# A change to a kernel

A Trainium2 kernel in raw Bass. Each change is traced through the code before it is run; then its result is given, and at the end why.

## The inputs

From the reference program:

~~~python
D_MODEL = 1024
BATCH = 1
SEQ = 512
DEPTH = 1
D_MIX = D_MODEL
A_WIDTH = D_MIX // 4
A_GROUPS = 4
A_GROUP_DIM = A_WIDTH // A_GROUPS
A_CHUNK = 128
B_WIDTH = D_MIX // 4
B_EXPAND = 64
B_HEADS = B_WIDTH // B_EXPAND
B_KDIM = B_EXPAND
B_VDIM = B_WIDTH // B_HEADS
B_FDIM = B_HEADS * B_KDIM
B_CHUNK = 128
C_WIDTH = D_MIX - A_WIDTH - B_WIDTH
C_HEAD_DIM = 64
C_HEADS = C_WIDTH // C_HEAD_DIM
C_BLOCK = 128
COL_WIDTHS = (A_WIDTH, A_WIDTH, A_WIDTH,
              B_FDIM, B_FDIM, B_WIDTH, B_WIDTH,
              C_WIDTH, C_WIDTH, C_WIDTH, C_WIDTH, C_HEADS)
D_IN = 3 * A_WIDTH + 2 * B_FDIM + 2 * B_WIDTH + 4 * C_WIDTH + C_HEADS
NORM_EPS = 1e-6
F_FLOOR = 1e-30
DEPTH_2 = 2
GRID_W = 64
BLOCK_Q = 128
EPS = 1e-6
N_BRANCH = 4
A_HEADS = 4
A_DH = 128
A_WIDTH_2 = A_HEADS * A_DH
A_CONV = 3
B_HEADS_2 = 8
B_KV = 2
B_DH = 64
B_WIDTH_2 = B_HEADS_2 * B_DH
ROPE_THETA = 10000.0
C_HEADS_2 = 8
C_DH = 64
C_WIDTH_2 = C_HEADS_2 * C_DH
C_WIN_R = 8
C_WIN_C = 16
D_HEADS = 4
def setup_inputs(seed=0):
    out = dict(first_inputs(seed))
    for name, value in second_inputs(seed + 1).items():
        if name != "x":
            out[name + "_2"] = value
    return out
def setup_inputs(seed=0):
    import zlib
    import numpy as np
    out = dict(_drawn_inputs(seed))
    spreads = {}
    factors = {'gmlp_ln_g': 8.0,
     'gmlp_ln_b': 8.0,
     'gmlp_b_s': 2.868,
     'hgrn_onorm_g': 3.458,
     'a_norm_g_2': 6.76,
     'b_qnorm_g_2': 8.0,
     'b_knorm_g_2': 8.0,
     'c_rpb_2': 51.767,
     'd_lambda_k1_2': 3.116,
     'd_subln_g_2': 4.403,
     'norm2_g_2': 2.961,
     'final_g_2': 8.186}
    for name, (base, spread) in spreads.items():
        noise = np.random.default_rng([zlib.crc32(name.encode()), seed]).standard_normal(out[name].shape)
        drawn = base * np.exp(spread * noise) if base else spread * noise
        out[name] = jnp.asarray(drawn.astype(out[name].dtype))
    for name, factor in factors.items():
        out[name] = (out[name] * factor).astype(out[name].dtype)
    return out
~~~

## The kernel

This version passes the check below. Parts that the changes do not touch are left out, as marked.

~~~python
from contextlib import ExitStack
import numpy as np
import concourse.bass as bass
from concourse import mybir
F32 = mybir.dt.float32
F32R = mybir.dt.float32r
BF16 = mybir.dt.bfloat16
U32 = mybir.dt.uint32
ACT = mybir.ActivationFunctionType
ALU = mybir.AluOpType
AX = mybir.AxisListType.X
P = 128
SEQ = 512
NT = SEQ // P
# ... lines 15 to 22 left out
DH = 64
SCALE = DH ** -0.5
HEADS = 8
# ... lines 26 to 44 left out
RPB_LEN = HEADS * RPB_HEAD
# ... lines 46 to 82 left out
def block2_dense(l):
# ... lines 84 to 87 left out
    for b in range(4):
        for half in range(2):
            out[f"G{b}{half}"] = Block(f"G{b}{half}", w, 0, KD, COL2["GL"] + 1024 * b + 512 * half, 512, "feat")
            out[f"U{b}{half}"] = Block(f"U{b}{half}", f"w_up_{'abcd'[b]}_2:{l}", 0, 4, 512 * half, 512, "feat", "y")
    for half in range(2):
        out[f"O{half}"] = Block(f"O{half}", f"w_out_2:{l}", 0, KD, 512 * half, 512, "tok", by_tile=half == 1)
    for f, n in enumerate(FFN_COLS):
# ... lines 95 to 97 left out
        for half in range(2):
            out[f"FD{f}{half}"] = Block(f"FD{f}{half}", f"w_ffn_down_2:{l}", FFN_COL0[f], n // P, 512 * half,
                                        512, "tok", "y", by_tile=half == 1 and f == len(FFN_COLS) - 1)
# ... lines 101 to 111 left out
def dense_plan():
# ... lines 113 to 118 left out
    for b in blocks:
        b.first_unit = len(units)
        b.nth = list(used)
# ... lines 122 to 139 left out
        self.seen = {}
    def __call__(self, name, more=1):
        self.seen[name] = self.seen.get(name, 0) + more
# ... lines 143 to 145 left out
def fox_items():
    return [dict(kind="fox", h=h, t=t, comp=0, kmax=(t + 1) * P, head=h, q=(h // 2, h % 2), k=(h // 2, h % 2),
                 v=(h * DH, DH), y=h * DH) for h in range(HEADS) for t in range(NT)]
def gqa_items():
    return [dict(kind="gqa", h=h, t=t, comp=0, kmax=SEQ, head=h, q=(h // 2, h % 2), k=(h // 4, h % 2),
                 v=((h // 4) * DH, DH), y=h * DH) for h in range(HEADS) for t in range(NT)]
def nat_items():
    return [dict(kind="nat", h=h, t=t, comp=0, kmax=NAT_KEYS, key0=GRID_R * NAT_C0[t], head=h, q=(h // 2, h % 2),
                 k=(h // 2, h % 2), v=(h * DH, DH), y=h * DH) for h in range(HEADS) for t in range(NT)]
# ... lines 155 to 162 left out
def row_groups(items):
    return [(it["q"], it["k"]) for it in items[::NT]]
def keeps_k(items, g):
    rows = row_groups(items)
# ... lines 167 to 199 left out
SCAN_ORDER = list(SCAN_VALUES.values())
def lambda_init(l):
    return 0.8 - 0.6 * float(np.exp(-0.3 * l))
def build(nc, a, out):
    blocks, units = dense_plan()
    by_name = {}
    for i, b in enumerate(blocks):
# ... lines 207 to 209 left out
    with ctx:
# ... lines 211 to 237 left out
        at = [0]
# ... lines 239 to 242 left out
        g_norm = [cols(KD) for _ in range(1 + 2 * DEPTH)]
        g_conv = [cols(24) for _ in range(DEPTH)]
        g_bias = [cols(2) for _ in range(DEPTH)]
        g_anorm = [cols(4) for _ in range(DEPTH)]
        g_sub = [cols(1) for _ in range(DEPTH)]
        g_q = [cols(DH) for _ in range(DEPTH)]
        g_k = [cols(DH) for _ in range(DEPTH)]
        lam = [cols(1) for _ in range(DEPTH)]
# ... lines 251 to 259 left out
        sg, sg0, both_ms, both_bias, rstd1 = (cols(NT) for _ in range(5))
        nm = cols(8)
        lsum = cols(8)
        lsum0 = cols(2 * NT)
        rs = cols(4)
        weight1 = cols(2)
        onorm = cols(DH)
        st32 = cols(32)
        st32b = cols(32)
        st32c = cols(32)
        wcol = cols(NT * 8)
        mcol = cols(NT * 8)
        hden = cols(4)
        one_col = cols(1)
        st40 = cols(40)
        ebl = cols(8)
        def view(t, off, shape):
            n = int(np.prod(shape))
            v = t[:, off:off + n]
            if len(shape) == 1:
                return v
            names = "abcd"[:len(shape)]
            kw = {names[i]: shape[i] for i in range(len(shape))}
            return v.rearrange("p (" + " ".join(names) + ") -> p " + " ".join(names), **kw)
        xn = merged
        gflat = gbuf[:, :, :].rearrange("p t d -> p (t d)")
        yflat = ytok[:, :, :].rearrange("p t d -> p (t d)")
        tflat = tab[:, :]
        nat_tables = [[tab[:, NAT_KEYS * (3 * i + j):NAT_KEYS * (3 * i + j + 1)] for j in range(3)] for i in range(2)]
        alibi_tables = [tab[:, TABW * i:TABW * (i + 1)] for i in range(2)]
        bias_rows = [tab[:, BIAS0 + BIAS_W * i:BIAS0 + BIAS_W * (i + 1)] for i in range(2)]
        sflat = sbufS[:, 0:2, :].rearrange("p t d -> p (t d)")
        ptflat = sbufPT[:, :, :].rearrange("p t d -> p (t d)")
        mflat = merged[:, :, :].rearrange("p t d -> p (t d)")
        q1, k1, v1 = view(set1, 0, (4, SEQ)), view(set1, 2048, (4, SEQ)), view(set1, 4096, (NT, SEQ))
        v1a = view(set1, 4096, (NT, 4, P + 1))
        q2, k2, v2 = view(set2, 0, (4, SEQ)), view(set2, 2048, (4, SEQ)), view(set2, 4096, (NT, SEQ))
        k2b = view(set2, 2048, (2, SEQ))
        v2b = view(set2, 3072, (NT, P))
        qraw = view(gflat, 0, (NT, SEQ))
        kraw = view(gflat, 2048, (NT, P))
        gate_tok = view(gflat, 3072, (NT, P))
        qs, ks, bb = view(set1, 0, (2, SEQ)), view(set1, 1024, (2, SEQ)), view(set1, 2048, (2, SEQ))
        vi, uu, vv = view(set1, 3072, (NT, 256)), view(set1, 4096, (NT, 256)), view(set1, 5120, (NT, 256))
        ssc = view(yflat, 0, (4, NT, P))
        cube, gelu_tanh = view(set1, 0, (2, SEQ)), view(set1, 1024, (2, SEQ))
        o_flat, o_squared, v_squared = set1[:, 2048:3072], set1[:, 3072:4096], set1[:, 0:1024]
        v_rows = nc.dram_tensor("v_rows", (SEQ, SEQ), F32, kind="Internal").ap()
        bank = [ctx.enter_context(nc.psum_tensor(f"bank{i}", [P, SEQ], F32)) for i in range(8)]
        SC, TP, PV = 4, 6, 7
        scaled = [gflat[:, 1024 * i:1024 * i + 1024] for i in range(2)]
        decay = set1[:, 4096:5120]
        ke, qe = view(gflat, 0, (2, SEQ)), view(gflat, 2048, (2, SEQ))
        keT = view(gflat, 1024, (3, 2, P))
        states = view(gflat, 3072, (3, 2, DH))
        row_i, row_f, row_w, row_m = (yflat[0:GATE_ROWS, 512 * i:512 * i + 512] for i in range(4))
        q_split, k_twice, k_low = ([t[:, j, :] for t in (yH, yL)] for j in range(3))
        row_b = gflat[0:GATE_ROWS, 2560:3072]
        cq_t, sq_t, ck_t, sk_t = (view(tflat, 256 * i, (NT, DH)) for i in range(4))
        rope_c, rope_s = gflat[:, 3072:3584], gflat[:, 3584:4096]
        pmat = view(mflat, 0, (2, 4, SEQ))
        gained = view(gflat, 0, (NT, SEQ))
        final_g = gflat[:, 0:D]
        first_p = view(set1, 0, (2 * NT, SEQ))
        squared = view(set1, 4096, (4 * NT, P))
        names = """
            x_tile0 x_tile1 x_tile2 x_tile3 ident_norm consts masks_ready landed0 landed1 landed2 w_hi w_lo groups free0 free1 free2 free3 free4 free5
            act_step dve_step gp_step
            one_set half_ready norm_sq norm_ms norm_sd rstd_ready gained_ready xn_ready xn2_ready tp_done tp_hi tp_free
            left_ready right_ready
            sc_done hi_done split_done k_low_done mx_done ex_done pt_done ptev pv_done y_done
            tab_dma0 tab_dma1 bias_dma0 bias_dma1 table_ready mask_dma v_out v_moved mb_done e_done qk_done p_done o_done hh_done
            sq_ready ms_ready sd_ready conv_done conv_tanh merged_ready merged_hi merged_lo qk_ready row_abs row_log rows_ready pad_zero logits_done rowt_done rowt_read mcol_ready
# ... lines 333 to 339 stand in the diff
        free = [S[f"free{j}"] for j in range(GATE_BANK + 1)]
        block = ctx.enter_context(nc.Block())
        def wsrc(b, k0, kn):
            name, _, l = b.weight.partition(":")
            w = a[name]
            w = w[int(l) if l else 0]
            return [w[b.row0 + k0 * P:b.row0 + (k0 + kn) * P, c:c + m].rearrange("(k p) n -> p k n", p=P)
                    for c, m in b.parts]
        def raw_view(u):
            b, k0, kn, _ = units[u]
            return wraw[:, u % RAW_SLOTS, 0:kn * b.cols].rearrange("p (k n) -> p k n", k=kn)
        landed_at, parts_seen = [], [0] * RAW_SLOTS
        for u, (b, _, _, _) in enumerate(units):
            parts_seen[u % RAW_SLOTS] += len(b.parts)
            landed_at.append(16 * parts_seen[u % RAW_SLOTS])
        def w_views(u):
            b, k0, kn, _ = units[u]
            width = P if b.gates else b.cols
            return [w[:, u % W_SLOTS, 0:kn * width].rearrange("p (k n) -> p k n", k=kn) for w in (wH, wL)]
        def gate_parts(u):
            return [(0, units[u][0].cols, 0)]
        fox_side = side_groups([by_name[(0, "UV")], by_name[(0, "AZ")]], done=1, idle=FOX_IDLE)
        uv_last, az_last = ([s for s, g in enumerate(fox_side) if g and g[0].name == name and g[1] == 3]
                            for name in ("UV", "AZ"))
        uv_end = uv_last[-1]
        def bcast_rows(name_ap, n):
            return bass.AP(tensor=name_ap.tensor, offset=name_ap.offset, ap=[[0, P], [1, n]])
        def small_loads():
            out = [(gflat[:, 3072:3200], a["causal"]), (gflat[:, 3200:3328], a["anti"]),
                   (rope[:, :, :, :], a["rope"]),
                   (lbt, a["lbT"]), (bf_col[0:8, :], a["fox_bT"]), (bs_t, a["bsT"])]
            out.append((onorm, bcast_rows(a["hgrn_onorm_g"][0], DH)))
            for l in range(DEPTH):
                out += [(g_norm[1 + 2 * l], a["norm1_gT"][l]), (g_norm[2 + 2 * l], a["norm2_gT"][l]),
                        (g_conv[l], a["convT"][l]), (g_bias[l][0:GATE_ROWS, :], a["gate_biasT"][l]),
                        (g_anorm[l], a["a_normT"][l]), (g_sub[l], a["sublnT"][l]),
                        (g_q[l], bcast_rows(a["b_qnorm_g_2"][l], DH)), (g_k[l], bcast_rows(a["b_knorm_g_2"][l], DH))]
                for i, n in enumerate(("d_lambda_q1_2", "d_lambda_k1_2", "d_lambda_q2_2", "d_lambda_k2_2")):
                    out.append((gflat[:, (4 * l + i) * DH:(4 * l + i + 1) * DH], bcast_rows(a[n][l], DH)))
            out.append((view(tflat, 0, (LEVELS + 1, P)), a["level_masks"]))
            return out
        loads = small_loads()
        CONSTS = 16 * len(loads)
        @block.sync
        def _(sp):
            n = Count()
            for t in range(NT):
                sp.dma_start(x[:, t, :], a["x"][0, t * P:(t + 1) * P, :]).then_inc(S[f"x_tile{t}"], 16)
            def weight(u):
                b, k0, kn, _ = units[u]
                if u >= RAW_SLOTS:
                    sp.wait_ge(S["w_lo"], u - RAW_SLOTS + 1)
                at_col = 0
                for piece, (_, width) in zip(wsrc(b, k0, kn), b.parts):
                    sp.dma_start(raw_view(u)[:, :, at_col:at_col + width], piece).then_inc(landed[u % RAW_SLOTS], 16)
                    at_col += width
            for u in range(RAW_SLOTS):
                weight(u)
            for dst, src in loads:
                sp.dma_start(dst, src).then_inc(S["consts"], 16)
            for u in range(RAW_SLOTS, len(units)):
                weight(u)
            for t in range(NT):
                last = t == NT - 1
                if not last:
                    sp.wait_ge(S["left_ready"], t + 1)
                sp.wait_ge(S["right_ready"], t + 1)
                cols_t = slice(SEQ if last else 0, D)
                sp.dma_start(out[0, t * P:(t + 1) * P, cols_t], x[:, t, cols_t]).then_inc(S["out_done"], 16)
            sp.wait_ge(S["out_done"], 16 * (NT + 1))
        @block.gpsimd
        def _(pool):
            def zeros(after):
                if after:
                    pool.wait_ge(S["groups"], after.groups_end)
                pool.memset(k_low[0][DH:P, :].bitcast(F32), 0.0)
                pool.memset(k_low[1][0:DH, :].bitcast(F32), 0.0).then_inc(S["low_zero"], 1)
            pool.dma_start(ident[:, :], a["ident"]).then_inc(S["ident_norm"], 16)
            pool.dma_start(g_norm[0], a["norm_gT"]).then_inc(S["ident_norm"], 16)
            pool.memset(one_col, 1.0).then_inc(S["one_set"], 1)
            pool.wait_ge(S["one_set"], 1)
            zeros(None)
            for j, t in enumerate((0, 1, 3)):
                src = bass.AP(tensor=a["nat_mask"].tensor, offset=16 * t * DH + DH - WIN_C - NAT_C0[t],
                              ap=[[DH, 16], [0, GRID_R], [1, WIN_C]])
                pool.dma_start(nat_mask[:, j, :], src).then_inc(S["mask_dma"], 16)
            pool.wait_ge(S["lvl_done"], 4 * LEVELS)
            pool.dma_start(view(gflat, 0, (4, P)), a["w_sT"]).then_inc(S["gp_step"], 16)
            for i, name in enumerate(("gmlp_ln_g", "gmlp_ln_b")):
# ... lines 429 to 439 stand in the diff
                gqa0 = 32 + 96 * l
                nat0, diff0 = gqa0 + 32, gqa0 + 64
                def zero_halves(after):
                    zeros(by_name[(l + 1, after)])
                zero_halves("U01")
                cv = by_name[(l + 1, "CV")]
                for t in range(NT):
                    pool.wait_ge(free[t], cv.nth[t] + 1)
                pool.dma_start(v_rows.rearrange("(t p) n -> p t n", p=P), v1).then_inc(S["v_out"], 16)
                pool.wait_ge(S["v_out"], 16 * (l + 1))
                for j in range(7):
                    src = bass.AP(tensor=v_rows.tensor, offset=8 * j * SEQ,
                                  ap=[[SEQ, 16], [GRID_C * SEQ, GRID_R], [1, SEQ]])
                    pool.dma_start((v2 if j % 2 else v1)[:, j // 2, :], src).then_inc(S["v_moved"], 16)
                pool.wait_ge(S["mx_done"], gqa0 + 1)
                for h in range(HEADS):
                    if h == 2:
                        zero_halves("U11")
                    if h >= 2:
                        pool.wait_ge(S["table_ready"], HEADS * l + h - 1)
                    off = l * (RPB_LEN + 2 * RPB_PAD) + RPB_PAD + RPB_LEN - 1 - RPB_HEAD * h - 14 * 31 - 46
                    src = bass.AP(tensor=a["rpb_rev"].tensor, offset=off, ap=[[1, 16], [31, GRID_R], [1, BIAS_W]])
                    pool.dma_start(bias_rows[h % 2], src).then_inc(S[f"bias_dma{h % 2}"], 16)
                for h in range(4):
                    if h == 2:
                        zero_halves("U21")
                    pool.wait_ge(S["mx_done"], nat0 + 32 if h < 2 else diff0 + 12 + 4 * (h - 2))
                    pool.dma_start(alibi_tables[h % 2], a["alibi"][h]).then_inc(S[f"tab_dma{h % 2}"], 16)
            pool.wait_ge(S["groups"], by_name[(DEPTH, "O0")].groups_end)
            pool.dma_start(final_g, bcast_rows(a["final_g_2"], D)).then_inc(S["gp_step"], 16)
        @block.tensor
        def _(pe):
            n = Count()
            unit = [0]
            def group(b, i, t, chunk=None, hidden=None):
                u = b.first_unit + i
                _, k0, kn, _ = units[u]
                if t == 0:
                    pe.wait_ge(S["w_lo"], u + 1)
                if i == 0 and b.nth[b.bank0 + t]:
                    pe.wait_ge(free[b.bank0 + t], b.nth[b.bank0 + t])
                H, L = (hH, hL) if b.src == "h" else (yH, yL)
                vh, vl = w_views(u)
                for kk in range(kn):
                    k = k0 + kk
                    if hidden is not None and t == 0:
                        pe.wait_ge(S["hid_ready"], hidden + k + 1)
                    for j in (0, 1, 2) if chunk is None else (0, 2, 1):
                        if chunk is not None and j < 2:
                            pe.wait_ge(S["tp_free" if j else "tp_hi"], chunk[j] + kk + 1)
                        act_part = (H, L, H)[j]
                        w_part = (vh, vh, vl)[j]
                        first = i == 0 and kk == 0 and j == 0
                        last = i == len(b.units) - 1 and kk == kn - 1 and j == 2
                        if b.orient == "tok":
                            mm = pe.matmul(bank[t][:, 0:b.cols], act_part[:, k, t * P:(t + 1) * P], w_part[:, kk, :],
                                           start=first, stop=last)
                        else:
                            mm = pe.matmul(bank[b.bank0 + t][:, :], w_part[:, kk, t * P:(t + 1) * P], act_part[:, k, :],
                                           start=first, stop=last)
                mm.then_inc(S["groups"], 1)
            def dense(l, name, fresh=0, between=None, start=0, stop=None, each=None, hidden=None,
                      by_chunk=None, gated=None):
                b = by_name[(l, name)]
                chunk = n.at("tp") - fresh + sum(kn for _, kn in b.units[:start])
                if b.by_tile:
                    stop = len(b.units) - 2
                for i, (_, kn) in list(enumerate(b.units))[start:stop]:
                    chunk += kn
                    if fresh and not (by_chunk and i == 0):
# ... lines 510 to 585 left out
            def softmax(items, v, side):
# ... lines 587 to 591 left out
                pe.wait_ge(S["low_zero"], n("low_zero"))
                for s in range(max(len(items) + 3, len(side))):
                    if s < len(items):
# ... lines 595 to 602 left out
                        if s % NT == 0:
                            pe.wait_ge(S["split_done"], n("split_done"))
                            if kind == "fox" and s >= 2 * NT:
                                pe.wait_ge(S["k_low_done"], s // NT - 1)
# ... lines 607 to 610 left out
                        if kind == "fox":
                            pe.matmul(dst[:, 0:kmax], row_sel[0:SPLIT_ROWS, it["h"]:it["h"] + 1].to_broadcast(
# ... lines 613 to 618 left out
                    if 2 <= s < len(items) + 2 and weighs(items[s - 2]):
                        it, y = items[s - 2], nth_y[s - 2]
                        if kind == "diff":
                            pe.wait_ge(S["a_ready"], n("a_ready"))
# ... lines 623 to 649 left out
            def mlstm(l, side):
                i0 = 32 * l
                for s in range(36):
                    if s < 32:
# ... lines 654 to 657 left out
                        pe.matmul(bank[TP][:, lo:hi], row_sel[0:SPLIT_ROWS, row:row + 1].to_broadcast([SPLIT_ROWS, P]),
# ... lines 659 to 734 left out
            def gmlp():
                pe.wait_ge(S["vn_ready"], 1)
                pe.wait_ge(S["tp_free"], n.at("tp"))
                for g in range(4):
                    mm = pe.matmul(bank[TP + g // 2][:, (g % 2) * 256:(g % 2) * 256 + 256],
                                   gflat[:, g * P:(g + 1) * P], vv[:, :, g * DH:(g + 1) * DH], start=True, stop=True)
                    mm.then_inc(S["mix_done"], 1)
# ... lines 742 to 753 left out
            softmax(fox_items(), v2, fox_side)
# ... lines 755 to 762 left out
            for l in range(DEPTH):
# ... lines 764 to 776 left out
                def row_columns(i):
                    if i == 0:
                        pe.wait_ge(S["rows_ready"], l + 1)
                        for t in range(NT):
                            for w, row in enumerate((row_w, row_m)):
# ... lines 782 to 839 left out
        def _(act):
# ... lines 841 to 845 left out
            def split(u):
                if u >= len(units):
                    return
                b, k0, kn, _ = units[u]
# ... lines 850 to 863 left out
            def dense(l, name, evac=None, between=None, start=0, stop=None):
                b = by_name[(l, name)]
                for i in list(range(len(b.units)))[start:stop]:
# ... lines 867 to 927 left out
            def gates(side, s):
                if s < len(side) and side[s]:
# ... lines 930 to 932 left out
                    if i == 3 and b.name[0] == "G":
                        half = int(b.name[2])
                        ready(b, t)
                        A(gbuf[:, t, half * SEQ:(half + 1) * SEQ], bank[t][:, :], ACT.Tanh, scale=0.5).then_inc(
                            free[t], 1)
            def second_k(items, g, k):
                ki, half = row_groups(items)[g][1]
                A(k_twice[g % 2][DH:P, :], k[DH * half:DH * half + DH, ki, :], ACT.Copy).then_inc(S["hi_done"], 1)
            def split_rows(items, g, q, k, blocks=(), after=None):
# ... lines 942 to 944 left out
                (qi, half), (ki, _) = row_groups(items)[g]
                r = slice(DH * half, DH * half + DH)
# ... lines 947 to 952 left out
                if not keeps_k(items, g):
                    A(k_twice[g % 2][0:DH, :], k[r, ki, :], ACT.Copy)
                    if items[0]["kind"] == "fox" and g >= 2:
                        return
                    ins = A(k_twice[g % 2][DH:P, :], k[r, ki, :], ACT.Copy)
# ... lines 958 to 963 left out
            def softmax(items, side, q=None, k=None, extra=None):
# ... lines 965 to 967 left out
                for s in range(max(len(items) + 5, len(side))):
# ... lines 969 to 999 left out
                    if kind == "diff" and 5 <= s < len(items) + 5 and weighs(items[s - 5]):
# ... lines 1001 to 1003 left out
                        A(squared[:, c, :], ytok[:, it["t"], it["y"]:it["y"] + P], ACT.Square,
                          accum_out=st32[:, c:c + 1]).then_inc(S["y_squared"], 1)
# ... lines 1006 to 1019 left out
            def lambdas(i):
                if i == 1:
                    act.wait_ge(S["lam_dot"], 1)
                    A(lam_tmp, lam_tmp, ACT.Exp).then_inc(S["lam_exp"], 1)
# ... lines 1024 to 1065 left out
            for g in range(2):
                split_rows(fox_items(), g, q2, k2, [by_name[(0, name)] for name in ("CQ", "CK")], by_name[(0, "CK")])
            for m in range(NT):
                act.wait_ge(S["ho_done"], m + 1)
                for half in range(2):
                    A(o_flat[:, m * 256:(m + 1) * 256].rearrange("p (g h d) -> p g h d", g=2, h=2)[:, :, half, :],
                      bank[SC + 2 * (m % 2) + half][:, 0:2 * DH].rearrange("p (g d) -> p g d", g=2),
# ... lines 1073 to 1080 left out
            def gated_mlp(s):
# ... lines 1082 to 1097 left out
                elif s == uv_end + 6:
                    act.wait_ge(S["ms_ready"], n("ms_ready", 2))
                    A(v_squared, vv, ACT.Square).then_inc(S["sq_ready"], 1)
                    n("sq_ready", 2)
                elif s == uv_end + 11:
                    act.wait_ge(S["ms_ready"], n("ms_ready"))
                    A(st32, st32, ACT.Sqrt).then_inc(S["sd_ready"], 1)
            softmax(fox_items(), fox_side, q2, k2, gated_mlp)
# ... lines 1106 to 1135 left out
            for l in range(DEPTH):
# ... lines 1137 to 1188 left out
                def av_between(i):
# ... lines 1190 to 1195 left out
                    elif i == 2:
# ... lines 1197 to 1199 left out
                        for g in range(2):
                            for half in range(2):
                                ins = A(k2b[64 * half:64 * half + 64, g, :],
                                        bank[SC + c % TR_BANKS][64 * g:64 * g + 64, :], ACT.Copy)
                                if (g, half) != (1, 1):
# ... lines 1205 to 1267 left out
                def gated_hi(half):
                    def between(i):
                        if i == 0:
                            for t in range(NT):
                                act.wait_ge(S["merged_ready"], n("merged_ready"))
                                A(hH[:, NT * half + t, :], merged[:, t, half * SEQ:(half + 1) * SEQ], ACT.Copy,
# ... lines 1274 to 1278 left out
                def left_out(t):
# ... lines 1280 to 1282 left out
                    if t == NT - 1:
                        act.wait_ge(S["left_ready"], NT)
                        act.dma_start(out[0, t * P:(t + 1) * P, 0:SEQ], x[:, t, 0:SEQ]).then_inc(S["out_done"], 16)
# ... lines 1286 to 1305 left out
        def _(dve):
            n = Count()
            V = nc.vector
            def then(ins):
                ins.then_inc(S["dve_step"], 1)
                dve.wait_ge(S["dve_step"], n("dve_step"))
            def split(u):
                if u >= len(units):
                    return
                b, k0, kn, _ = units[u]
# ... lines 1316 to 1335 left out
            def dense(l, name, evac=None, between=None, start=0, stop=None):
                b = by_name[(l, name)]
                for i in list(range(len(b.units)))[start:stop]:
# ... lines 1339 to 1345 left out
            def half_square(t, half):
                src = x[:, t, half * SEQ:(half + 1) * SEQ]
# ... lines 1348 to 1435 left out
            def residual(half):
                def evac(b, t):
                    V.tensor_tensor(x[:, t, half * SEQ:(half + 1) * SEQ], x[:, t, half * SEQ:(half + 1) * SEQ],
# ... lines 1439 to 1447 left out
            def per_group(dst, src, col, groups):
                w = src.shape[1] // groups
                return (dst.rearrange("p (g d) -> p g d", g=groups), src.rearrange("p (g d) -> p g d", g=groups),
                        col.unsqueeze(2).to_broadcast([P, groups, w]))
            def split_rows(items, g, q, k):
                (qi, half), (ki, _) = row_groups(items)[g]
                r, other = slice(DH * half, DH * half + DH), slice(DH * (1 - half), DH * (1 - half) + DH)
# ... lines 1455 to 1461 left out
                if not keeps_k(items, g) and (items[0]["kind"] != "fox" or g < 2):
                    ins = V.tensor_tensor(k_low[g % 2][r, :], k[r, ki, :], k_twice[g % 2][r, :].bitcast(F32),
# ... lines 1464 to 1470 left out
            def nat_table(h, kinds):
                if kinds[0] == 0:
                    dve.wait_ge(S[f"bias_dma{h % 2}"], n(f"bias{h % 2}", 16))
                for j in kinds:
                    rows = bias_rows[h % 2]
                    bias = bass.AP(tensor=rows.tensor, offset=rows.offset + NAT_SHIFT[j],
                                   ap=[list(rows.ap[0]), [1, WIN_C], [31, GRID_R]])
                    ins = V.scalar_tensor_tensor(out=column_rows(nat_tables[h % 2][j]), in0=bias, scalar=1.0 / SCALE,
                                                 in1=nat_mask[:, j, :].unsqueeze(2).to_broadcast([P, WIN_C, GRID_R]),
# ... lines 1480 to 1483 left out
            def softmax(l, items, side, q=None, k=None, extra=None):
                i0 = n("items", len(items)) - len(items)
                nth_y = y_numbers(items, n)
                a0 = n.at("a_ready")
                kind = items[0]["kind"]
                for s in range(max(len(items) + 4, len(side) + 1)):
# ... lines 1490 to 1504 left out
                    if s < len(items):
# ... lines 1506 to 1512 left out
                        if kind in ("nat", "diff"):
# ... lines 1514 to 1517 left out
                            else:
                                j = first_slot(it)
                                if it["h"] >= 2:
                                    dve.wait_ge(S["a_ready"], a0 + j + 1)
# ... lines 1522 to 1531 left out
                    if 1 <= s <= len(items) and items[s - 1]["comp"] == 1:
# ... lines 1533 to 1538 left out
                        V.scalar_tensor_tensor(out=sbufS[:, y % 3, :], in0=sbufS[:, y % 3, :], scalar=c,
                                               in1=first_p[:, j, :], op0=ALU.mult, op1=ALU.add).then_inc(
                            S["a_ready"], 1)
                        n("a_ready")
                    if s % NT == 2 and NT < s < len(items) - NT:
                        split_rows(items, s // NT + 1, q, k)
                    if kind == "nat" and s % NT in (0, 3) and s // NT + 1 < HEADS:
# ... lines 1546 to 1548 left out
                    if s < len(side) and side[s] and side[s][2] == 1:
                        b, u, _ = side[s]
                        split(b.first_unit + u + LOOK)
            def merge(l, br, half):
                gate = by_name[(l, f"G{br}{half}")]
                def evac(b, t):
                    evacuated(gate, t)
                    cols = slice(half * SEQ, (half + 1) * SEQ)
# ... lines 1557 to 1567 left out
            def gated_lo(half):
                def between(i):
                    if i == 0:
                        for t in range(NT):
                            dve.wait_ge(S["merged_hi"], n("merged_hi"))
                            k = NT * half + t
                            V.scalar_tensor_tensor(out=hL[:, k, :], in0=merged[:, t, half * SEQ:(half + 1) * SEQ],
# ... lines 1575 to 1592 left out
            def constants_part(i):
                if i == 1:
# ... lines 1595 to 1606 left out
                    V.tensor_tensor(lb, lbt, lbt, ALU.subtract).then_inc(S["lam_dot"], 1)
                elif i == 2:
                    dve.wait_ge(S["masks_ready"], 1)
                    dve.wait_ge(S["lam_exp"], 1)
# ... lines 1611 to 1654 left out
            def summed_gates(i):
# ... lines 1656 to 1683 left out
                elif i == 3:
                    dve.wait_ge(S["late"], 1)
                    V.tensor_tensor(gflat[:, 0:1024].rearrange("p (c t) -> p c t", t=P),
                                    b8[:, :, P - 1:P].to_broadcast([P, 8, P]), b8, ALU.subtract).then_inc(
# ... lines 1688 to 1692 left out
            def level_logs(lev):
                m = CHUNK >> (lev + 1)
                bh, dh = halves(lev, bflat), halves(lev, decay)
                border = bh[:, :, 0, m - 1:m].to_broadcast([P, 1024 // (2 * m), m])
# ... lines 1697 to 1707 left out
            def hgrn_states():
                dve.wait_ge(S["upd_done"], 3)
                for m in range(3):
                    for g in range(2):
                        for half in range(2):
                            r = slice(DH * half, DH * half + DH)
                            c0 = (2 * (m % 2) + g) * P + DH * half
# ... lines 1715 to 1729 left out
                    then(V.tensor_copy(ebl, gflat[:, 2048:3072].rearrange("p (c t) -> p c t", t=P)[:, :, P - 1]))
                    V.tensor_tensor(gflat[:, 2048:3072], gflat[:, 2048:3072], qs_f, ALU.mult)
                    V.tensor_tensor(gflat[:, 0:1024], gflat[:, 0:1024], ks_f, ALU.mult).then_inc(S["ke_ready"], 1)
                elif i == 2:
                    level_logs(0)
                elif i == 3:
                    dve.wait_ge(S["keT_done"], 3)
                    level_products(0)
                    hgrn_states()
            dense(0, "CK", between=chunk_decays)
            def hgrn_level(lev):
                if lev + 1 < LEVELS:
                    level_logs(lev + 1)
                for h in range(4):
                    dve.wait_ge(S["lvl_done"], 4 * lev + h + 1)
                    if lev:
                        dve.wait_ge(S["lvl_used"], 4 * (lev - 1) + h + 1)
                    V.copy_predicated(ssc[:, h, :, :], masks[:, lev, :].bitcast(U32).unsqueeze(1).to_broadcast([P, NT, P]),
                                      bank[SC + h][:, :].rearrange("p (n t) -> p n t", n=NT)).then_inc(
                        S["lvl_used"], 1)
                if lev + 1 < LEVELS:
                    level_products(lev + 1)
            dense(0, "CV", between=hgrn_level)
            dense(0, "CZ", lambda b, t: silu(merged[:, t, 512:1024], bank[t][:, :], b, t),
                  between=lambda i: hgrn_level(4 + i))
            dense(0, "UV", stop=1)
            for g in range(2):
                split_rows(fox_items(), g, q2, k2)
            tanh_out[0] = gelu_tanh
            v_f = set1[:, 5120:6144]
            def gelu(t):
                dve.wait_ge(S["tanh_ready"], n("tanh_ready"))
                slot = tanhs[0] % 2
                tanhs[0] += 1
                V.scalar_tensor_tensor(out=uu[:, t, :], in0=gelu_tanh[:, slot, 0:256], scalar=1.0,
                                       in1=bank[t][:, 0:256], op0=ALU.add, op1=ALU.mult)
                V.scalar_tensor_tensor(out=vv[:, t, :], in0=gelu_tanh[:, slot, 256:512], scalar=1.0,
                                       in1=bank[t][:, 256:512], op0=ALU.add, op1=ALU.mult).then_inc(free[t], 1)
            def gated_mlp(s):
                v_g, _, mean = per_group(v_f, v_f, st32c[:, 0:16], 16)
                o_g, _, r_g = per_group(o_flat, o_flat, st32b[:, 0:16], 16)
                if s - 1 in uv_last:
                    t = uv_last.index(s - 1)
                    dve.wait_ge(S["gsq"], n("gsq"))
                    then(V.tensor_scalar(cube[:, t % 2, :], cube[:, t % 2, :], GELU_A, 1.0, ALU.mult, ALU.add))
                    V.tensor_tensor(cube[:, t % 2, :], cube[:, t % 2, :], bank[t][:, :], ALU.mult).then_inc(S["gin2"], 1)
                if s - 3 in uv_last:
                    gelu(uv_last.index(s - 3))
                if s - 1 in az_last:
                    t = az_last.index(s - 1)
                    silu(merged[:, t, 0:256], bank[t][:, 0:256], by_name[(0, "AZ")], t)
                if s == 3:
                    dve.wait_ge(S["sq_ready"], n("sq_ready"))
                    group_sums(st32[:, 0:16], o_squared, 16)
                    V.tensor_scalar(st32[:, 0:16], st32[:, 0:16], 1.0 / DH, EPS, ALU.mult, ALU.add).then_inc(
                        S["ms_ready"], 1)
                elif s == uv_end + 4:
                    for t in range(NT):
                        evacuated(by_name[(0, "UV")], t)
                    group_sums(st32c[:, 0:16], v_f, 16)
                elif s == uv_end + 5:
                    then(V.tensor_scalar(st32c[:, 0:16], st32c[:, 0:16], 1.0 / DH, None, ALU.mult))
                    V.tensor_tensor(v_g, v_g, mean, ALU.subtract).then_inc(S["ms_ready"], 1)
                elif s == uv_end + 9:
                    dve.wait_ge(S["sq_ready"], n("sq_ready"))
                    group_sums(st32[:, 16:32], v_squared, 16)
                    V.tensor_scalar(st32[:, 16:32], st32[:, 16:32], 1.0 / DH, 4 * EPS, ALU.mult, ALU.add).then_inc(
                        S["ms_ready"], 1)
                elif s == uv_end + 10:
                    dve.wait_ge(S["gp_step"], 16 * 4)
                    then(V.tensor_tensor(gflat[:, 0:512], gflat[:, 0:512], gflat[:, 1024:1536], ALU.mult))
# ... lines 1801 to 1807 stand in the diff
                    then(V.tensor_tensor(o_g, o_g, onorm.unsqueeze(1).to_broadcast([P, 16, DH]), ALU.mult))
# ... lines 1809 to 1819 stand in the diff
            lo_chunks((2, 3), hH, hL, lambda k: 0.5)
            def gated_part(i):
                if i == 1:
                    for t in range(NT):
                        evacuated(by_name[(0, "AZ")], t)
                    dve.wait_ge(S["mix_done"], 4)
                    for g in range(4):
                        tmp = view(sflat, 256 * g, (NT, DH))
                        then(V.scalar_tensor_tensor(
                            out=tmp, in0=bank[TP + g // 2][:, (g % 2) * 256:(g % 2) * 256 + 256].rearrange(
                                "p (n d) -> p n d", n=NT), scalar=bs_t[:, g:g + 1], in1=uu[:, :, g * DH:(g + 1) * DH],
                            op0=ALU.add, op1=ALU.mult))
                        dst = merged[:, :, g * DH:(g + 1) * DH]
                        ins = V.scalar_tensor_tensor(out=dst, in0=tmp, scalar=0.5, in1=dst, op0=ALU.mult, op1=ALU.mult)
                    ins.then_inc(S["y_ready"], 1)
                elif i == 2:
                    lo_chunks((0, 1), hH, hL, lambda k: 0.5)
            dense(0, "O0", residual(0), between=gated_part)
            dve.wait_ge(S["gp_step"], 16 * 5)
            o1 = by_name[(0, "O1")]
            def gained_rows(t):
                ready(o1, t)
                V.tensor_tensor(x[:, t, SEQ:D], x[:, t, SEQ:D], bank[t][:, :], ALU.add).then_inc(free[t], 1)
                evacuated(o1, t)
                V.tensor_tensor(gained[:, t, :], x[:, t, SEQ:D], yflat[:, SEQ:D], ALU.mult).then_inc(
                    S["gained_ready"], 1)
            def both_bias_of(t):
                dve.wait_ge(S["norm_sq"], 2 * NT + 2 * t + 1)
                col = slice(t, t + 1)
                then(V.tensor_tensor(both_ms[:, col], ss[:, col], ss0[:, col], ALU.add))
                V.scalar_tensor_tensor(out=both_bias[:, col], in0=both_ms[:, col], scalar=EPS, in1=sg0[:, col],
                                       op0=ALU.mult, op1=ALU.add).then_inc(S["norm_ms"], 1)
            dense(0, "O1", between=left_squares(by_name[(0, "O0")], yflat[:, 0:SEQ]), stop=3)
            gained_rows(0)
            both_bias_of(0)
            reciprocal_root(0, sg)
            xn_left(0)
            dve.wait_ge(S["gained_ready"], NT + 1)
            xn_right(0, gained[:, 0, :])
            for t in (1, 2, 3):
                gained_rows(t)
            for t in (1, 2, 3):
                both_bias_of(t)
            for t in (1, 2, 3):
                reciprocal_root(t, sg)
                xn_left(t)
            split(by_name[(1, "AQ")].first_unit)
            dve.wait_ge(S["norm_sd"], n("norm_sd"))
            V.reciprocal(rstd1, both_ms).then_inc(S["rstd_ready"], 1)
            n("rstd_ready")
            for l in range(DEPTH):
                L = l + 1
                def B(*names):
                    return [by_name[(L, name)] for name in names]
                def rope_tables(i):
                    if i != 1:
                        return
                    for tc, ts, gain in ((cq_t, sq_t, g_q[l]), (ck_t, sk_t, g_k[l])):
                        V.tensor_tensor(tc, rope[:, 0, :, :], gain.unsqueeze(1).to_broadcast([P, NT, DH]), ALU.mult)
                        for j in range(2):
                            def pick(z, jj):
                                return z.rearrange("p t (g j d) -> p t g j d", g=2, j=2)[:, :, :, jj, :]
                            gsw = gain.rearrange("p (g j d) -> p g j d", g=2, j=2)[:, :, 1 - j, :]
                            for gg in range(2):
                                V.tensor_tensor(pick(ts, j)[:, :, gg, :], pick(rope[:, 1, :, :], j)[:, :, gg, :],
                                                gsw[:, gg, :].unsqueeze(1).to_broadcast([P, NT, 16]), ALU.mult)
                normed(L, "AQ", g_norm[1 + 2 * l], None, rope_tables,
                       () if l else [(t, gained[:, t, :]) for t in (1, 2, 3)])
                def logits_evac():
                    V.memset(row_b, 0.0)
                    dve.wait_ge(S["logits_done"], l + 1)
# ... lines 1891 to 1932 left out
                def conv_silu(c):
                    dve.wait_ge(S["conv_tanh"], n("conv_tanh"))
                    dst, _, h = heads[c]
                    V.scalar_tensor_tensor(out=dst[:, h, :], in0=sbufPT[:, c % 2, :], scalar=1.0, in1=sbufS[:, c % 2, :],
                                           op0=ALU.add, op1=ALU.mult).then_inc(S["qk_ready"], 1)
                def rotate(t):
                    for z, heads, tc, ts, r, at_c in ((qraw[:, t, :], 8, cq_t, sq_t, st40[:, 8 * t:8 * t + 8], 0),
# ... lines 1940 to 1943 left out
                        V.tensor_tensor(xc.rearrange("p (h d) -> p h d", h=heads), z3,
                                        tc[:, t, :].unsqueeze(1).to_broadcast([P, heads, DH]), ALU.mult)
                        for g in range(2):
                            for j in range(2):
                                lo = 32 * g + 16 * j
                                sw = 32 * g + 16 * (1 - j)
                                ins = V.tensor_tensor(xs.rearrange("p (h d) -> p h d", h=heads)[:, :, lo:lo + 16],
                                                      z3[:, :, sw:sw + 16],
                                                      ts[:, t, lo:lo + 16].unsqueeze(1).to_broadcast([P, heads, 16]), ALU.mult)
                        then(ins)
                        then(V.tensor_tensor(xc, xc, xs, ALU.add))
                        ins = V.tensor_tensor(z3, xc.rearrange("p (h d) -> p h d", h=heads),
                                              r.unsqueeze(2).to_broadcast([P, heads, DH]), ALU.mult)
# ... lines 1957 to 2017 left out
                for s in range(36):
# ... lines 2019 to 2046 left out
                    if s % 4 == 1:
                        b, u, _ = side_groups(B("G00", "G01"), B("CQ")[0])[s]
                        split(b.first_unit + u + LOOK)
                y_g, _, mean = per_group(yflat, yflat, st32c[:, 0:16], 16)
# ... lines 2051 to 2055 left out
                def ln_scales(i):
# ... lines 2057 to 2061 left out
                    elif i == 2:
                        dve.wait_ge(S["sd_ready"], n("sd_ready"))
                        then(V.reciprocal(st32b[:, 0:16], st32[:, 0:16]))
                        then(V.tensor_scalar(st32b[:, 0:16], st32b[:, 0:16], 0.5, None, ALU.mult))
                dense(L, "CQ", between=ln_mean, start=1)
                def ao_evac(b, t):
                    silu(ytok[:, t, :], ytok[:, t, :], b, t)
                    evacuated(b, t)
                    z, _, r = per_group(ytok[:, t, :], ytok[:, t, :], st32b[:, 4 * t:4 * t + 4], 4)
# ... lines 2071 to 2102 left out
                def head_means(heads, squares):
                    dve.wait_ge(S["y_squared"], 4 * NT * l + squares)
                    ms = by_head(st32, heads)
                    V.tensor_scalar(ms, ms, 1.0 / P, EPS, ALU.mult, ALU.add).then_inc(S["ms_ready"], 1)
                def head_scales(heads):
                    dve.wait_ge(S["sd_ready"], n("sd_ready"))
                    r = by_head(st32b, heads)
                    then(V.reciprocal(r, by_head(st32, heads)))
                    then(V.tensor_scalar(r, r, 1.0 - lambda_init(l), None, ALU.mult))
                def scaled_head(h):
                    z = ytok[:, :, h * P:(h + 1) * P]
                    r = by_head(st32b, slice(h, h + 1)).to_broadcast([P, NT, P])
# ... lines 2115 to 2140 left out
                for name in ffn_order():
# ... lines 2142 to 2160 left out
                    elif name == ffn_order()[-1]:
                        if L == DEPTH:
                            dve.wait_ge(S["gp_step"], 16 * 6)
# ... lines 2164 to 2169 left out
def constants():
# ... lines 2171 to 2181 left out
    cos = np.concatenate([np.cos(z) for z in ang for _ in range(2)], 1).astype(f)
# ... lines 2183 to 2235 left out
~~~

## The check

Each version is built for the chip and then run in the instruction-level simulator with its race detector on. The run must end, and the outputs must be finite and agree with the reference within bounds. A version can fail by a data race, a semaphore race, a deadlock, NaN or inf, wrong values, a read of memory that it has not written, or a refusal by the build. The simulator fills memory that was never written with NaN and refuses most reads of bytes that still belong to an earlier tile. The race detector takes semaphore waits and drains, with what follows from them, as order. Queue order serves between TensorE's matmuls and transposes, except in the row-tile case below; on another engine it does not order a compute instruction's write after an earlier compute instruction's read, whatever the distance. It also counts as data races, when nothing orders them, two engines on one PSUM bank and 32-partition quadrant, reads included; two matmuls from different row tiles of one tiling mode into one bank and quadrant; and two Pool instructions in which different Q7 cores both read or both write the same 16 partitions, the cores being counted from each operand's start partition. A wait on an engine's compute instruction covers its earlier compute instructions. Most reads of SBUF or PSUM bytes last written under another tensor's name are refused, padding included.

## Change 1, to the kernel above

~~~diff
--- before.py
+++ after.py
@@ -333,7 +333,7 @@
             tanh_ready ropeq_ready y_ready hid_hi hid_ready
             z_ready ez_ready ln_ready lb_ready d_ready ed_ready lvl_ready lvl_done lvl_used
             ke_ready keT_done keT_read upd_done st_ready ho_done ho_read late gin gsq gin2 sq_taken
-            vn_ready mix_done lam_dot lam_exp out_done a_ready y_squared low_zero
+            v_scaled v_gained vn_ready mix_done lam_dot lam_exp out_done a_ready y_squared low_zero
         """.split()
         S = {n: ctx.enter_context(nc.semaphore(n)) for n in names}
         landed = [S["landed0"], S["landed1"], S["landed2"]]
@@ -429,11 +429,21 @@
                 pool.dma_start(gflat[:, 512 + 256 * i:768 + 256 * i], bcast_rows(a[name][0], 256)).then_inc(
                     S["gp_step"], 16)
             pool.dma_start(view(gflat, 1024, (4, P)), a["keep4"]).then_inc(S["gp_step"], 16)
-            for g, (_, (ki, half)) in list(enumerate(row_groups(fox_items())))[2:]:
+            def key_lows(g, ki, half):
                 r = slice(DH * half, DH * half + DH)
                 pool.wait_ge(S["hi_done"], g + 1)
                 pool.tensor_tensor(k_low[g % 2][r, :], k2[r, ki, :], k_twice[g % 2][r, :].bitcast(F32),
                                    ALU.subtract).then_inc(S["k_low_done"], 1)
+            for g, (_, (ki, half)) in list(enumerate(row_groups(fox_items())))[2:]:
+                key_lows(g, ki, half)
+            pool.wait_ge(S["gp_step"], 16 * 4)
+            pool.wait_ge(S["v_scaled"], 1)
+            pool.wait_ge(S["k_low_done"], HEADS - 2)
+            pool.tensor_tensor(vv, vv, gflat[:, 512:768].unsqueeze(1).to_broadcast([P, NT, 256]), ALU.mult).then_inc(
+                S["v_gained"], 1)
+            pool.wait_ge(S["v_gained"], 1)
+            pool.tensor_tensor(vv, vv, gflat[:, 768:1024].unsqueeze(1).to_broadcast([P, NT, 256]), ALU.add).then_inc(
+                S["vn_ready"], 1)
             pool.wait_ge(S["y_ready"], 1)
             pool.dma_start(yflat[:, 0:D], bcast_rows(a["final_norm_g"], D)).then_inc(S["gp_step"], 16)
             for l in range(DEPTH):
@@ -1801,7 +1811,8 @@
                 elif s == uv_end + 12:
                     dve.wait_ge(S["sd_ready"], n("sd_ready"))
                     then(V.reciprocal(st32b, st32))
-                    then(V.tensor_tensor(v_g, v_g, st32b[:, 16:32].unsqueeze(2).to_broadcast([P, 16, DH]), ALU.mult))
+                    V.tensor_tensor(v_g, v_g, st32b[:, 16:32].unsqueeze(2).to_broadcast([P, 16, DH]), ALU.mult).then_inc(
+                        S["v_scaled"], 1)
                 elif s == uv_end + 14:
                     then(V.tensor_tensor(o_g, o_g, r_g, ALU.mult))
                 elif s == uv_end + 15:
@@ -1809,11 +1820,6 @@
                 elif s == uv_end + 16:
                     V.tensor_tensor(merged[:, :, 256:512], merged[:, :, 256:512],
                                     o_flat.rearrange("p (t d) -> p t d", t=NT), ALU.mult).then_inc(S["y_ready"], 1)
-                elif s == uv_end + 17:
-                    then(V.tensor_tensor(vv, vv, gflat[:, 512:768].unsqueeze(1).to_broadcast([P, NT, 256]), ALU.mult))
-                elif s == uv_end + 19:
-                    V.tensor_tensor(vv, vv, gflat[:, 768:1024].unsqueeze(1).to_broadcast([P, NT, 256]),
-                                    ALU.add).then_inc(S["vn_ready"], 1)
             softmax(0, fox_items(), fox_side, q2, k2, gated_mlp)
             tanh_out[0] = sbufPT
             lo_chunks((4, 5, 6, 7), hH, hL, lambda k: 0.5)
~~~

### Trace

1. The diff, in order.
 - The names list gains `v_scaled` and `v_gained`.
 - Pool: the loop body over fox groups 2 to 7 becomes `key_lows`. Pool then waits on `gp_step` 64, `v_scaled` 1 and `k_low_done` 6. It multiplies `vv` by `gflat[:, 512:768]` with `v_gained`, waits, and adds `gflat[:, 768:1024]` with `vn_ready`.
 - DVE at `uv_end + 12`: the `v_g` scaling increments `v_scaled` instead of `dve_step`, and its own wait goes.
 - DVE at `uv_end + 17` and `+ 19`: the gain and bias operations go, with one `then` wait and the old `vn_ready`.

2. Is `key_lows` the same work? `row_groups` takes `items[::NT]` of 32 fox items, giving 8 groups. `[2:]` leaves g = 2, 3, 4, 5, 6, 7. With q = k = (h // 2, h % 2), g = 2 gives ki 1, half 0, g = 5 gives ki 2, half 1, and g = 7 gives ki 3, half 1. The waits are `hi_done` 3 through 8. The six increments leave `k_low_done` at 6, and `HEADS - 2` is 6, so the new wait is reachable. Only Pool increments it, and PE waits at values up to 7 - 1 = 6. Nothing here changes for PE.

3. Do the gain and bias bytes exist when Pool reads them? `gp_step` receives 16 each from `w_sT`, `gmlp_ln_g`, `gmlp_ln_b` and `keep4`, which is 64 in all. The fifth increment is issued by Pool after `y_ready`, later on the same queue, so 64 means all four have fully landed. For i = 0 the columns are 512:768 and for i = 1 they are 768:1024, matching the two operands. The DVE multiply at `uv_end + 10` writes 0:512 and reads 1024:1536, clear of both.

4. Is `vv` complete when Pool starts? `v_f` is `set1[:, 5120:6144]`, the 1024 columns of `vv`. DVE subtracts the mean at `+5`, ACT squares `vv` at `+6`, and DVE waits on `sq_ready` at `+9`. At `+12` the reciprocal is followed by its `then`, and the scaling of `v_g` increments `v_scaled`. A wait on that covers the earlier DVE instructions, and ACT's read is ordered before DVE's write through `sq_ready`. No printed DVE line after it touches `vv`, since the two that did were removed. Closed.

5. Are the Pool operations legal? Operands are `[P, 4, 256]`, SBUF only, starting at partition 0; the broadcast input has step 0 in the middle dimension and leaves partitions in dim 0. Neither operation touches PSUM. The DVE previously used the same unbitcast operands, so the element types agree. The arithmetic is the same multiply then add.

6. Could different Q7 cores meet? For g = 7 `key_lows` starts at partition 64, so core 0 serves 64 to 79, whereas the full-height multiply gives those to core 4. The wait on `k_low_done` at 6 sits between them and covers the earlier memsets at `DH:P` too. The multiply and add use the same core map, and `v_gained` 1 separates the write from the read. After the add, the next Pool compute is the memset in `zero_halves("U01")`. It waits for `groups` of a layer 1 block; PE issues those after `gmlp`, which waits on `vn_ready`. The memset therefore follows the add.

7. Does the removed wait at `+12` expose DVE state? The scaling reads `st32b[:, 16:32]`. At `+14`, `o_g` is multiplied by `st32b[:, 0:16]`, already settled by the reciprocal's `then`, and touches `set1[:, 2048:3072]`, apart from `vv`. The `then` at `+14` waits on a later DVE instruction and so covers the scaling before any later rewrite of `st32b`. `n("dve_step")` advances once per `then` call, so fewer calls keep count and waits matched. The softmax's own steps run both before and after these side steps, and the printed ones show no reliance on the side waits.

8. Does PE lose an order when `vn_ready` comes from Pool? `gmlp` reads `gflat[:, 0:512]`, finished by DVE at `+10`. Pool's wait on `v_scaled`, issued at `+12`, carries that to PE. It also writes banks 6 and 7, and bank 7 is `PV`. The old increment at `+19` covered DVE up to there, while the new one covers DVE only to `+12`. Can a late DVE read of bank 7 meet the new matmul? `gmlp` also waits `tp_free` at `n.at("tp")`. DVE runs `lo_chunks((4, 5, 6, 7))` and `lo_chunks((2, 3))` after the whole softmax and before `dense(0, "O0")`, whose `gated_part(1)` needs `mix_done`. The lines 755 to 762 placing PE's transposes are left out. The printed DVE order fits `gmlp` standing after those six chunks, in which case `tp_free` comes from after the softmax and covers every DVE read of bank 7. ACT's reads were never covered directly by the old DVE increment.

9. Could the queues cycle? Pool finishes all `key_lows` first, so PE's fox scores never wait behind the new waits. `v_scaled` comes from DVE, whose softmax depends on PE and ACT but on no later Pool result. Pool then waits `y_ready` 1, raised at `+16`, and issues the fifth DMA. DVE wants `gp_step` 80 only after `dense(0, "O0")`, which needs `mix_done` and thus `vn_ready`, and Pool raises that before waiting on `y_ready`. There is no cycle. The later `yflat` DMA only moves further back.

10. Who overwrites Pool's inputs next? `gained` covers `gflat[:, 0:2048]` and is written by DVE after O0, hence after `mix_done` 4. PE gave that after `vn_ready`, which covers both Pool reads. Later writes to the columns of `vv` in `set1` also lie beyond that chain. `fox_side` holds only UV and AZ, so no gate evacuation reaches `gbuf` in this window.

11. Each new semaphore has one increment and a wait at 1, from one engine. Two more names leave the list short of the 256 semaphores the Trainium skill states per NeuronCore, of which some are reserved.

12. Weighing: no certain fault was met. The riskiest new access is Pool's full-height write to `vv` after the half-height `key_lows`, closed by `pool.wait_ge(S["k_low_done"], HEADS - 2)`. The residual doubt is bank 7 in `gmlp`, resting on the `tp_free` wait with its count partly out of view. The forecast is a pass.

Verdict before the run: it passes the check (chance of passing: 88 in 100).

### Result

The version passed the check.

## Why change 1 passed

A near version failed with a data race:

~~~text
RaceCondition: Serialization hazard (Pool instruction with Q7 core 0 reading SBUF partitions 64-79 then Pool instruction with Q7 core 4 reading SBUF partitions 64-79): the earlier instruction is Pool instruction #23 and engine Pool is only synchronized with Pool instructions through #22 when the current instruction issues; two Q7 cores both reading, or both writing, the same 16 SBUF partitions at the same time can corrupt data and hang the Pool engine (seen on trn2 hardware). Make the Pool engine wait for the earlier instruction's completion before it issues the current one.
Earlier instruction:
[cut]
~~~

From that version to this one:

~~~diff
--- before.py
+++ after.py
@@ -439,4 +439,5 @@
             pool.wait_ge(S["gp_step"], 16 * 4)
             pool.wait_ge(S["v_scaled"], 1)
+            pool.wait_ge(S["k_low_done"], HEADS - 2)
             pool.tensor_tensor(vv, vv, gflat[:, 512:768].unsqueeze(1).to_broadcast([P, NT, 256]), ALU.mult).then_inc(
                 S["v_gained"], 1)
~~~

The easiest place to break is inside Pool, between the last `key_lows` and the first full-height multiply. For g = 7, half is 1, so `k_low[g % 2][r, :]` starts at partition 64, and counting Q7 cores from the operand's start gives partitions 64 to 79 to core 0. `vv` starts at partition 0, so the multiply gives the same partitions to core 4. Queue order does not keep the cores apart. `pool.wait_ge(S["k_low_done"], HEADS - 2)` does: the loop makes exactly six increments, so a wait at 6 means the g = 7 subtraction is complete.

The near version differs only by lacking that line. Its message names core 0 then core 4, both reading partitions 64-79, with Pool synchronised only through #22 when #23 matters. #23 is likely the g = 7 subtraction, and the later instruction likely the multiply. The waits on `gp_step` and `v_scaled` did not cover it.

The deciding rule is in the check's text and in the message. The Trainium skill's GPSIMD page supports it: consecutive Pool instructions are no barrier between cores.

The handover of `vv` holds separately. DVE increments `v_scaled` on its last write, `v_gained` separates Pool's multiply from its add, and `vn_ready` on the add releases `gmlp`.

The trace in hindsight. Step 6 decided it: it gave partitions 64 to 79 to core 0 and to core 4, and closed the pair with the `k_low_done` wait at 6. The near version's message confirms that pair of cores. Step 2's count of six increments makes the wait both reachable and sufficient. Step 8 rested on left-out lines for the place of `gmlp` and the `tp_free` count. The pass settles for the simulator that no bank 7 conflict was reported, but does not show which wait ordered it. Step 7's view of the softmax's own order was also only partly visible; no race was reported there either. No chip run is shown.

To carry over. When full-height work is added to the Pool queue behind instructions that start at partition 64, check for a wait on the last such instruction's own completion, at its full count; waits on DMA or another engine may stop one instruction short.
